# A change to a kernel

A Trainium2 kernel in Tile for eight cores. Each change is traced through the code before it is run; then its result is given, and at the end why.

## The inputs

From the reference program:

~~~python
D_MODEL = 1024
BATCH = 1
SEQ = 512
DEPTH = 2
GRID_W = 64
CTX_LEN = 256
CONV_WIDTH = 512
CONV_TAPS = 3
HG_WIDTH = 512
HG_HEADS = 4
HG_HEAD_DIM = HG_WIDTH // HG_HEADS
MIX_WIDTH = CONV_WIDTH + HG_WIDTH
PROJ_WIDTH = 3 * CONV_WIDTH + 5 * HG_WIDTH
PROJ_SPLITS = (CONV_WIDTH, 2 * CONV_WIDTH, 3 * CONV_WIDTH, 3 * CONV_WIDTH + HG_WIDTH, 3 * CONV_WIDTH + 2 * HG_WIDTH, 3 * CONV_WIDTH + 3 * HG_WIDTH, 3 * CONV_WIDTH + 4 * HG_WIDTH)
CTX_STATE_LO = 3 * CONV_WIDTH + HG_WIDTH
CTX_STATE_HI = 3 * CONV_WIDTH + 4 * HG_WIDTH
CHUNK = 16
N_GROUPS = 4
EXPERTS_PER_GROUP = 8
N_EXPERTS = N_GROUPS * EXPERTS_PER_GROUP
TOP_K = 2
D_EXPERT = 512
ROUTE_BLOCK = 128
N_MOD = 6
NORM_EPS = 1e-6
kernel_name = 'hybrid_conv_hgrn2_hmoe_dit'
_first_inputs = setup_float32
_narrow_inputs = setup_float32
~~~

The reference program's inputs, by name, type and shape, before any split over the cores:

~~~text
x: bfloat16 [1, 512, 1024]
c: bfloat16 [1, 1024]
ctx: bfloat16 [1, 256, 1024]
c_ctx: bfloat16 [1024]
norm_w: bfloat16 [2, 2, 1024]
w_ada: bfloat16 [2, 1024, 6144]
b_ada: bfloat16 [2, 6144]
w_in: bfloat16 [2, 1024, 4096]
conv_w: bfloat16 [2, 3, 512]
conv_norm_w: bfloat16 [2, 512]
hg_lb: bfloat16 [2, 2, 512]
hg_norm_w: bfloat16 [2, 128]
w_out: bfloat16 [2, 1024, 1024]
w_rg: bfloat16 [2, 1024, 4]
b_rg: bfloat16 [2, 4]
w_re: bfloat16 [2, 1024, 32]
b_re: bfloat16 [2, 32]
w_e_gu: bfloat16 [2, 32, 1024, 1024]
w_e_down: bfloat16 [2, 32, 512, 1024]
final_norm_w: bfloat16 [1024]
~~~

## The kernel

This version passes the check below. Parts that the changes do not touch are left out, as marked.

~~~python
import numpy as np
import ml_dtypes
import concourse.bass as bass
from concourse import mybir
F32 = mybir.dt.float32
BF = mybir.dt.bfloat16
U32 = mybir.dt.uint32
I32 = mybir.dt.int32
ACT = mybir.ActivationFunctionType
ALU = mybir.AluOpType
AX = mybir.AxisListType
DBG = None
# ... lines 13 to 15 left out
LOG_FLOOR = 2e-9
# ... lines 17 to 30 left out
def _const_tables():
# ... lines 32 to 35 left out
    for si, H in enumerate(LEVELS):
# ... lines 37 to 49 left out
    ident = np.eye(n, dtype=np.float32)
    su = (tau < t).astype(np.float32)
    iota = np.broadcast_to(np.arange(n, dtype=np.float32)[None], (n, n))
    s = np.arange(n)[:, None]
    tt = (s // 32) * 32 + np.arange(32)[None, :]
    same8 = (s // 8) == (tt // 8)
    mf = same8 & (s <= tt)
    mb = same8 & (s >= tt)
    m8 = (s // 16) == (tt // 16)
    masks = np.concatenate([mf, mb, m8], axis=1).astype(np.float32)
    ones = np.ones((n, n), np.float32)
    cmean = np.zeros((n, n), np.float32)
    cmean[:64, :] = 1.0 / 512
    a = np.concatenate([ident, ones / 1024], axis=1)
    b = np.concatenate([W.reshape(n, -1), wo.reshape(n, -1), su, iota, masks, ones, ones / 128, cmean], axis=1)
    return a.astype(ml_dtypes.bfloat16), b.astype(ml_dtypes.bfloat16)
C_W = 0
C_WO = C_W + 2 * NSET * 128
C_SU = C_WO + 256
C_IOTA = C_SU + 128
C_MASK = C_IOTA + 128
C_ONES = C_MASK + 96
# ... lines 72 to 84 stand in the diff
    out = outs[0]
    V, S, G, T = nc.vector, nc.scalar, nc.gpsimd, nc.tensor
    def dbg(name, ap):
# ... lines 88 to 90 left out
        d = nc.dram_tensor("dbg_" + name, sh, ap.dtype)
        DBG.append("dbg_" + name)
# ... lines 93 to 98 stand in the diff
        spool = es.enter_context(tc.sbuf_pool(name="work", bufs=1))
        class _Cur:
            def tile(self, *a, **k):
                return self.cur.tile(*a, **k)
        pool = _Cur()
        pool.cur = spool
        init_es = ExitStack()
        ipool = init_es.enter_context(tc.sbuf_pool(name="init", bufs=1))
# ... lines 107 to 114 stand in the diff
        ta, tb = _const_tables()
# ... lines 116 to 141 stand in the diff
            w = wpool.tile([128, 8, 640], BF, name="win", tag="win")
            src = ins["w_in"][l].rearrange("(kt p) c -> p kt c", p=128)
            for dst, sec in ((128, 4), (192, 5), (0, 3), (64, 3), (384, 0), (448, 7), (512, 1), (576, 2)):
                nc.sync.dma_start(out=w[:, :, dst:dst + 64], in_=src[:, :, bass.ds(pid * 64 + sec * 512, 64)])
            nc.sync.dma_start(out=w[:, :, 256:384], in_=src[:, :, bass.ds((pid // 2) * 128 + 6 * 512, 128)])
            return w
        def load_wout(l, gate=None):
            wr = wpool.tile([128, 4, 1024], BF, name="wor", tag="wor")
            wc = wpool.tile([128, 4, 1024], BF, name="woc", tag="woc")
            if gate is not None:
                gate(wc[:, 0, 0:1])
            nc.sync.dma_start(out=wc[:], in_=ins["w_out"][l, 0:512, :].rearrange("(r p) d -> p r d", p=128))
            nc.sync.dma_start(out=wr[:], in_=ins["w_out"][l, 512:1024, :].rearrange("(h p) d -> p h d", p=128))
            wr36 = wpool.tile([128, 8, 36], BF, name="wr36", tag="wr36")
            nc.sync.dma_start(out=wr36[:, :, 0:4], in_=ins["w_rg"][l].rearrange("(kt p) c -> p kt c", p=128))
            nc.sync.dma_start(out=wr36[:, :, 4:36], in_=ins["w_re"][l].rearrange("(kt p) c -> p kt c", p=128))
            wrf = wpool.tile([128, 8, 36], F32, name="wrf", tag="wrf")
            G.tensor_copy(wrf, wr36[:])
            brf = wpool.tile([128, 36], BF, name="brf", tag="brf")
            nc.sync.dma_start(out=brf[:, 0:4], in_=ins["b_rg"][l:l + 1, :].broadcast_to([128, 4]))
            nc.sync.dma_start(out=brf[:, 4:36], in_=ins["b_re"][l:l + 1, :].broadcast_to([128, 32]))
            return wr, wc, wrf, brf
        def load_expert(l, e, p):
            gu = p.tile([128, 8, 1024], BF, name="gu", tag="gu", bufs=3 if p is epool else 1)
            dn = p.tile([128, 4, 1024], BF, name="dn", tag="dn", bufs=3 if p is epool else 1)
            for h in range(2):
                nc.sync.dma_start(out=gu[:, 4 * h:4 * h + 4, :], in_=ins["w_e_gu"][l, e, 512 * h:512 * h + 512].rearrange("(kt p) c -> p kt c", p=128))
            nc.sync.dma_start(out=dn[:], in_=ins["w_e_down"][l, e].rearrange("(kt p) c -> p kt c", p=128))
# ... lines 170 to 178 stand in the diff
        def ada(l, w):
            mine = cpool.tile([128, 12], F32, name="mine", tag="mine", bufs=2)
            p_ = ps([128, 6, 2])
            for j in range(6):
                for kt in range(8):
                    T.matmul(p_[:, j, :], lhsT=w[:, kt, j * 128:j * 128 + 128], rhs=sc[:, kt, :], start=(kt == 0), stop=(kt == 7))
            V.tensor_tensor(mine[:].rearrange("p (j v) -> p j v", v=2), p_[:], vat[:, R_BA + 6 * l:R_BA + 6 * l + 6].unsqueeze(2).broadcast_to([128, 6, 2]), op=ALU.add)
            return mine
        allm = [cpool.tile([128, 8, 12], F32, name="allm", tag="allm%d" % l) for l in range(2)]
        xT = cpool.tile([128, 8, 96], F32, name="xT")
        xps = ps([128, 8, 128], BF)
        for dt in range(8):
            T.transpose(xps[:, dt, 0:96], xin[:, dt * 128:dt * 128 + 128], ca[0:96, 0:96])
        V.tensor_copy(xT[:], xps[:, :, 0:96])
        epst = cpool.tile([128, 1], F32, name="epst")
        V.memset(epst[:], EPS)
        mine0 = ada(0, wada0)
        with tc.collective(replica_groups=GROUP, shared_outs=[allm[0][:]], sems=1) as cc:
# ... lines 197 to 213 stand in the diff
            return mods
        def halves(nt):
            return [(0, 0, 64)] + ([(1, 64, 96)] if nt == 96 else [])
        def mtt(dst, src, mod, nt, op, k0=0, k1=8):
            for v, c0, c1 in halves(nt):
                V.tensor_tensor(dst[:, :, c0:c1], src[:, :, c0:c1], mod[:, k0:k1, v:v + 1].broadcast_to([128, k1 - k0, c1 - c0]), op=op)
        def rstd_of(ssps, dst):
            lnv = pool.tile(list(dst.shape), F32, name="lnv", tag="lnv%d" % dst.shape[-1])
# ... lines 222 to 227 stand in the diff
            for dt in range(8):
                T.matmul(p_[:], lhsT=ca[:, 128:256], rhs=sq[:, dt, :], start=(dt == 0), stop=(dt == 7))
            r = pool.tile([128, nt], F32, name="rstd", tag="rstd%d" % nt)
            rstd_of(p_[:], r[:])
            return r
# ... lines 233 to 238 stand in the diff
                mtt(dst, xn[:], mods["B%d" % i], nt, ALU.add)
                V.tensor_copy(dstb, dst)
            else:
                mtt(dstb, xn[:], mods["B%d" % i], nt, ALU.add)
        def mixer(l, every, mid):
            last = l == 1
            w = win[l]
            ntk = 64 if last else 96
            groups = ("lat",) if last else ("lat", "ctx")
            send = pool.tile([128, 8, 2, ntk], BF, name="send", tag="send")
            def tok_rhs(g, kt):
                return every[0][:, kt] if g == "lat" else every[1][:, kt]
            def tile_lhs(ti, kt):
                if ti < 4:
                    return every[0][:, kt, 2 * ti:2 * ti + 2, :]
                return every[1][:, kt, 4 * (ti - 4):4 * (ti - 4) + 4, :]
# ... lines 255 to 278 stand in the diff
            gpos = {"lat": (0, 512), "ctx": (512, 256)}
            for g in groups:
                o, n = gpos[g]
# ... lines 282 to 296 stand in the diff
                for kt in range(8):
                    T.matmul(p1[:], lhsT=w[:, kt, 384:512], rhs=tok_rhs(g, kt), start=(kt == 0), stop=(kt == 7))
                p2 = ps([128, n])
                for kt in range(8):
# ... lines 301 to 308 stand in the diff
                S.activation(hvs[:], p2[64:128, :], ACT.Copy)
                pc = ps([64, n])
# ... lines 311 to 316 left out
                for i, (ap, di) in enumerate(taps):
                    T.matmul(pc[:], lhsT=dgs[l][:, di, :], rhs=ap, start=(i == 0), stop=(i == len(taps) - 1))
# ... lines 319 to 325 stand in the diff
            tiles = (0, 1, 2, 3) if last else (0, 1, 2, 3, 4, 5)
            for ti in tiles:
                pl = ps([128, 512])
                pd = ps([128, 256])
                for d in range(2):
                    lh = lgf[:, ti, d * 64:d * 64 + 64]
# ... lines 332 to 338 stand in the diff
            forder = [4, 5, 0, 1, 2, 3]
            border = [5, 4, 3, 2, 1, 0]
            pt = ps([128, 6])
            for i in range(6):
                T.matmul(pt[0:64, i:i + 1], lhsT=lgf[:, forder[i], 0:64], rhs=ones[:, 0:1], start=True, stop=True)
                T.matmul(pt[64:128, i:i + 1], lhsT=lgf[:, border[i], 64:128], rhs=ones[:, 0:1], start=True, stop=True)
            dch = pool.tile([128, 6], F32, name="dch", tag="dch")
            S.activation(dch[:], pt[:], ACT.Exp)
            eo = pool.tile([128, 6, 128], BF, name="eo", tag="eo")
            for d in range(2):
                p_ = ps([128, 6, 64])
                T.matmul(p_[:], lhsT=cb[:, C_WO + d * 128:C_WO + d * 128 + 128], rhs=lgf[:, :, d * 64:d * 64 + 64], start=True, stop=True)
                S.activation(eo[:, :, d * 64:d * 64 + 64], p_[:], ACT.Exp)
            V.tensor_tensor(KO, eo[:], kt_[:], op=ALU.mult)
            Sb = pool.tile([128, 6, 128], BF, name="Sb", tag="Sb")
            if not last:
                G.memset(Sb[0:64, 4, :], 0.0)
                G.memset(Sb[64:128, 5, :], 0.0)
            stp = None
            for i in range(5):
# ... lines 359 to 361 left out
                st = pool.tile([128, 128], F32, name="st", tag="st", bufs=3)
                if stp is None:
                    V.tensor_copy(st[:], p_[:])
                else:
                    V.scalar_tensor_tensor(st[:], stp[:], dch[:, i:i + 1], p_[:], op0=ALU.mult, op1=ALU.add)
                if forder[i + 1] in tiles:
                    G.tensor_copy(Sb[0:64, forder[i + 1], :], st[0:64, :])
                if border[i + 1] in tiles:
                    G.tensor_copy(Sb[64:128, border[i + 1], :], st[64:128, :])
                stp = st
            QD = pool.tile([128, 768], BF, name="QD", tag="QD")
            KD = pool.tile([128, 768], BF, name="KD", tag="KD")
            QI = pool.tile([128, 768], BF, name="QI", tag="QI")
            for g in groups:
                o, n = gpos[g]
                t0, nt = o // 128, n // 128
                q3 = qc[:, o:o + n].rearrange("p (t c) -> p t c", c=128)
# ... lines 379 to 426 stand in the diff
                for b in range(4):
                    sl = slice(32 * b, 32 * b + 32)
                    V.tensor_tensor(P[sl, :, sl], po3[sl, :, sl], c1[sl], op=ALU.add)
                po = ps([128, n])
                for j in range(nt):
                    ti = t0 + j
# ... lines 433 to 439 stand in the diff
            o = pool.tile([128, 4, nt], F32, name="osum", tag="osum")
            rv = rx[:].rearrange("p (h two) a t -> p h two a t", two=2)
            V.tensor_tensor(o[:], rv[:, :, 0, 1, 0:nt], rv[:, :, 1, 1, 0:nt], op=ALU.add)
# ... lines 443 to 447 left out
            T.matmul(p_[:], lhsT=cb[:, C_M128:C_M128 + 128], rhs=sqo[:], start=True, stop=True)
            p2 = ps([64, nt])
            for r in range(8):
                T.matmul(p2[:], lhsT=cb[0:64, C_CM:C_CM + 64], rhs=sqc[0:64, r, :], start=(r == 0), stop=(r == 7))
            rso = pool.tile([128, 4, nt], F32, name="rso", tag="rso")
            rsc = pool.tile([64, nt], F32, name="rsc", tag="rsc")
            rstd_of(p_[:], rso[:])
            rstd_of(p2[:], rsc[:])
# ... lines 456 to 463 stand in the diff
                p_ = ps([128, 4, 128])
                for j in range(4):
                    dt = hf * 4 + j
                    for r in range(4):
                        T.matmul(p_[:, j, 0:nt], lhsT=wc[:, r, dt * 128:dt * 128 + 128], rhs=yc[:, r, :], start=(r == 0), stop=False)
                    for h in range(4):
                        T.matmul(p_[:, j, 0:nt], lhsT=wr[:, h, dt * 128:dt * 128 + 128], rhs=yr[:, h, :], start=False, stop=(h == 3))
                tm = pool.tile([128, 4, nt], F32, name="tm", tag="tm", bufs=2)
# ... lines 472 to 478 stand in the diff
            _, _, wrf, brf = wo
            p_ = ps([nt, 36])
# ... lines 481 to 483 left out
            V.tensor_tensor(Lg[0:nt, 0:4], p_[:, 0:4], brf[0:nt, 0:4], op=ALU.add)
            V.tensor_tensor(Le[:], p_[:, 4:36], brf[0:nt, 4:36], op=ALU.add)
# ... lines 486 to 493 left out
            S.activation(eg[:], Lg[0:nt, 0:4], ACT.Exp, bias=sm[:, 1:2], accum_out=sm[:, 2:3])
            V.reciprocal(sm[:, 3:4], sm[:, 2:3])
            oh = pool.tile([nt, 4], F32, name="oh", tag="oh")
            V.tensor_scalar(oh[:], iota32[0:nt, 0:4], sm[:, 0:1], -1e30, op0=ALU.not_equal, op1=ALU.mult)
            Lm = pool.tile([nt, 4, 8], F32, name="Lm", tag="Lm")
            V.tensor_tensor(Lm[:], Le[:].rearrange("p (g e) -> p g e", g=4), oh[:].unsqueeze(2).broadcast_to([nt, 4, 8]), op=ALU.add)
            m8 = pool.tile([nt, 8], F32, name="m8", tag="m8")
            mi = pool.tile([nt, 8], U32, name="mi", tag="mi")
            lm = Lm[:].rearrange("p g e -> p (g e)")
            V.max(m8[:], lm)
            V.max_index(mi[:], m8[:], lm)
            V.tensor_copy(sm[:, 4:6], mi[:, 0:2])
            V.tensor_scalar(sm[:, 6:7], m8[:, 0:1], -1.0, None, op0=ALU.mult)
            S.activation(sm[:, 7:8], m8[:, 1:2], ACT.Exp, bias=sm[:, 6:7])
            V.tensor_scalar(sm[:, 8:9], sm[:, 7:8], 1.0, None, op0=ALU.add)
# ... lines 509 to 512 left out
            gb = pool.tile([nt, 32], F32, name="gb", tag="gb")
            V.tensor_scalar(ga[:], iota32[0:nt, :], sm[:, 4:5], sm[:, 10:11], op0=ALU.is_equal, op1=ALU.mult)
# ... lines 515 to 523 stand in the diff
            V.tensor_copy(mg[:], gall[:, :, bass.ds(pid * 4, 4)])
            sel = pool.tile([nt, 8, 4], BF, name="sel", tag="sel")
            V.tensor_scalar(sel[:], mg[:], 0.0, None, op0=ALU.not_equal)
            pz = ps([nt, 8, 4])
            T.matmul(pz[:], lhsT=cb[0:nt, C_SU:C_SU + nt], rhs=sel[:], start=True, stop=False, skip_group_check=True)
            for r in range(7):
                T.matmul(pz[:, r + 1:8, :], lhsT=ones[0:nt, 0:nt], rhs=sel[:, r:r + 1, :].broadcast_to([nt, 7 - r, 4]), start=False, stop=(r == 6), skip_group_check=True)
            pcn = ps([128, 4])
            for r in range(8):
                T.matmul(pcn[:], lhsT=ones[0:nt, 0:128], rhs=sel[:, r, :], start=(r == 0), stop=(r == 7))
            ci = pool.tile([128, 4], I32, name="ci", tag="ci")
            V.tensor_scalar(ci[:], pcn[:], 127.0, None, op0=ALU.add)
            V.tensor_scalar(ci[:], ci[:], 7, None, op0=ALU.arith_shift_right)
            xe = pool.tile([128, 4], F32, name="xe", tag="xe")
            V.tensor_scalar(xe[:], ci[:], -1.0, 0.0, op0=ALU.add, op1=ALU.max)
            bend = pool.tile([128, 5], F32, name="bend", tag="bend")
            V.memset(bend[:, 0:1], 0.0)
            for e in range(4):
                V.tensor_tensor(bend[:, e + 1:e + 2], bend[:, e:e + 1], xe[:, e:e + 1], op=ALU.add)
# ... lines 543 to 595 left out
        def block(l, h2d, part, tokc, sidc, gate, gu, dn):
# ... lines 597 to 626 left out
            G.indirect_dma_start(out=part[:, :], out_offset=bass.IndirectOffsetOnAxis(ap=sidc, axis=0), in_=Y[:], in_offset=None, compute_op=ALU.add)
        def moe(l, h2d, part, gall, nt, ex, done):
# ... lines 629 to 636 left out
            with tc.For_i(0, nx) as i:
                ev = nc.values_load(emap[0:1, bass.ds(i, 1)], engines=(mybir.EngineType.SP,), min_val=0, max_val=3)
                gu = pool.tile([128, 8, 1024], BF, name="gu", tag="gu")
                dn = pool.tile([128, 4, 1024], BF, name="dn", tag="dn")
                for h in range(2):
                    nc.sync.dma_start(out=gu[:, 4 * h:4 * h + 4, :], in_=ins["w_e_gu"][l, bass.ds(ev, 1), 512 * h:512 * h + 512].rearrange("o (kt p) c -> p (o kt) c", p=128))
                nc.sync.dma_start(out=dn[:], in_=ins["w_e_down"][l, bass.ds(ev, 1)].rearrange("o (kt p) c -> p (o kt) c", p=128))
                t1 = pool.tile([128, 1], U32, name="t1", tag="t1")
                s1 = pool.tile([128, 1], U32, name="s1", tag="s1")
                g1 = pool.tile([128, 1], F32, name="g1", tag="g1")
                V.tensor_copy(t1[:], tok[:, bass.ds(i + 4, 1)])
# ... lines 648 to 663 stand in the diff
            mods = expand(l)
            with tc.sbuf_pool(name="mix%d" % l, bufs=1) as pool.cur:
# ... lines 666 to 670 left out
                with tc.collective(replica_groups=GROUP, shared_outs=[evl[:], evc[:]], sems=1) as cc:
                    (recv,) = cc.sems
                    inc = cc.remote_dma_broadcast_einops(evl[:], hb[:, :, 0:64], remote_sem=recv, repeat="R p k t -> S p k R t")
# ... lines 674 to 691 stand in the diff
                    def conv_diags(l):
                        cw = cpool.tile([64, 7], F32, name="cw", tag="cw%d" % l)
                        w0 = vt[0:64, R_CV + 3 * l:R_CV + 3 * l + 1]
                        w1 = vt[0:64, R_CV + 3 * l + 1:R_CV + 3 * l + 2]
                        w2 = vt[0:64, R_CV + 3 * l + 2:R_CV + 3 * l + 3]
                        V.tensor_scalar(cw[:, 0:1], w0, hv01[:, 0:1], None, op0=ALU.mult)
                        V.tensor_scalar(cw[:, 1:2], w2, hv01[:, 0:1], None, op0=ALU.mult)
                        V.tensor_scalar(cw[:, 2:3], w0, hv01[:, 1:2], None, op0=ALU.mult)
                        V.tensor_scalar(cw[:, 3:4], w2, hv01[:, 1:2], None, op0=ALU.mult)
                        V.tensor_copy(cw[:, 4:5], w1)
                        V.tensor_copy(cw[:, 5:6], w0)
# ... lines 703 to 709 stand in the diff
                    after(evc[:, 0, 0, 0:1])(wada1[:, 0:1])
                    wada1 = wada1[:].rearrange("p (k c) -> p k c", k=8)
                    nc.sync.dma_start(out=wada1, in_=wsrc[1])
                if l == 0:
                    wo = load_wout(l, gate=after(evc[:, 0, 0, 0:1]))
# ... lines 715 to 724 stand in the diff
                    if l == 0:
                        mine.append(ada(1, wada1))
                mine = []
                send = mixer(l, every, mid)
                if l == 0:
# ... lines 730 to 733 left out
                    G.memset(zt0[:], 0.0)
                    for l_, n_ in ((0, 96), (1, 64)):
                        h2d.append(nc.dram_tensor("h2d%d" % l_, [8 * n_, 1024], BF))
                        part.append(nc.dram_tensor("part%d" % l_, [8 * n_ + 128, 1024], BF))
                        nc.sync.dma_start(out=part[l_][:, :].rearrange("(a p) f -> p a f", p=128), in_=zt0[:].unsqueeze(1).broadcast_to([128, (8 * n_ + 128) // 128, 1024]))
                rx = pool.tile([128, 8, 2, nt], BF, name="rx", tag="rx")
                with tc.collective(replica_groups=GROUP, shared_outs=[rx[:]], sems=1) as cc:
                    (recv,) = cc.sems
                    inc = cc.remote_dma_broadcast_einops(rx[:].rearrange("p r a t -> p r (a t)"), send[:].rearrange("p r a t -> p r (a t)"), remote_sem=recv, rearrange="R p S f -> S p R f")
# ... lines 743 to 746 left out
            with tc.sbuf_pool(name="moe%d" % l, bufs=1) as pool.cur:
# ... lines 748 to 757 left out
                for dt in range(8):
                    T.transpose(p_[:, dt, :], h2b[:, dt, :], ident)
# ... lines 760 to 772 left out
                        cc.wait_inc(cc.sems[2], i3, acquire=[allm[1][:]])
# ... lines 774 to 779 stand in the diff
                with tc.collective(replica_groups=GROUP, shared_outs=[rf], sems=1) as cc:
# ... lines 781 to 783 left out
                for hf in range(2):
                    p_ = ps([128, 4, nt])
                    for j in range(4):
                        dt = hf * 4 + j
                        for r in range(8):
                            T.matmul(p_[:, j, :], lhsT=rf[:, r, dt * 128:dt * 128 + 128], rhs=ca[0:nt, 0:nt], start=(r == 0), stop=(r == 7))
                    tm = pool.tile([128, 4, nt], F32, name="tm", tag="tm", bufs=2)
                    mtt(tm[:], p_[:], mods[5], nt, ALU.mult, hf * 4, hf * 4 + 4)
                    V.tensor_tensor(xT[:, hf * 4:hf * 4 + 4, 0:nt], xT[:, hf * 4:hf * 4 + 4, 0:nt], tm[:], op=ALU.add)
                dbg("xend%d" % l, xT[:])
            pool.cur = spool
        pool.cur = es.enter_context(tc.sbuf_pool(name="fin", bufs=1))
        r = norm_stats(64)
        xn = pool.tile([128, 8, 64], F32, name="xn", tag="xn")
        V.tensor_tensor(xn[:], xT[:, :, 0:64], r[:].unsqueeze(1).broadcast_to([128, 8, 64]), op=ALU.mult)
        yb = pool.tile([128, 8, 64], BF, name="yb", tag="yb")
        V.tensor_tensor(yb[:], xn[:], vt[:, R_FN:R_FN + 8].unsqueeze(2).broadcast_to([128, 8, 64]), op=ALU.mult)
        p_ = ps([64, 8, 128], BF)
# ... lines 802 to 811 left out
~~~

## The check

Each version is built for the chip and then run in the instruction-level simulator with its race detector on. The run must end, and the outputs must be finite and agree with the reference within bounds. A version can fail by a data race, a semaphore race, a deadlock, NaN or inf, wrong values, a read of memory that it has not written, or a refusal by the build. The simulator fills memory that was never written with NaN and refuses most reads of bytes that still belong to an earlier tile. Tile gives a tile its slot at its first write; tiles of one tag take their slots in the order in which the code first writes them, while other ready work may be reordered; a deadlock over slots is found when the kernel is built. The race detector takes semaphore waits and drains, with what follows from them, as order. Queue order serves between TensorE's matmuls and transposes, except in the row-tile case below; on another engine it does not order a compute instruction's write after an earlier compute instruction's read, whatever the distance. It also counts as data races, when nothing orders them, two engines on one PSUM bank and 32-partition quadrant, reads included; two matmuls from different row tiles of one tiling mode into one bank and quadrant; and two Pool instructions in which different Q7 cores both read or both write the same 16 partitions, the cores being counted from each operand's start partition. A wait on an engine's compute instruction covers its earlier compute instructions. Most reads of SBUF or PSUM bytes last written under another tensor's name are refused, padding included.

## Change 1, to the kernel above

~~~diff
--- before.py
+++ after.py
@@ -72,13 +72,12 @@
 C_M128 = C_ONES + 128
 C_CM = C_M128 + 128
 C_END = C_CM + 128
-R_NW = 0
-R_FN = 32
-R_HG = 40
-R_CN = 42
-R_LB = 58
-R_CV = 60
-R_C, R_CC, R_BA = 0, 8, 16
+R_FN = 0
+R_HG = 8
+R_CN = 10
+R_LB = 18
+R_CV = 20
+R_C, R_CC, R_BA, R_NW = 0, 8, 16, 28
 def kernel(tc, ins, outs):
     nc = tc.nc
     pid = nc.partition_id()
@@ -93,6 +92,8 @@
         nc.sync.dma_start(out=d.ap() if hasattr(d, "ap") and callable(getattr(d, "ap")) else d[tuple(slice(None) for _ in sh)], in_=ap)
     from contextlib import ExitStack
     with ExitStack() as es:
+        ET = mybir.EngineType
+        es.enter_context(tc.manual_schedule(engines={ET.SP, ET.Pool, ET.Activation}))
         cpool = es.enter_context(tc.sbuf_pool(name="const", bufs=1))
         wpool = es.enter_context(tc.sbuf_pool(name="wts", bufs=1))
         epool = es.enter_context(tc.sbuf_pool(name="exp", bufs=1))
@@ -107,8 +108,8 @@
         pp = es.enter_context(tc.psum_pool(name="ps", bufs=8))
         def ps(shape, dt=F32, name="ps"):
             return pp.tile(shape, dt, name=name, tag="ps")
-        vca = ipool.tile([28, 128], BF, name="vca")
-        vec = ipool.tile([128, 128], BF, name="vec")
+        vca = ipool.tile([60, 128], BF, name="vca")
+        vec = cpool.tile([32, 128], BF, name="vec")
         ca = cpool.tile([128, 256], BF, name="ca")
         cb = cpool.tile([128, C_END], BF, name="cb")
         xin = ipool.tile([96, 1024], BF, name="xin")
@@ -116,26 +117,19 @@
         cadram = nc.inline_tensor(ta, name="catab")
         cdram = nc.inline_tensor(tb, name="ctab")
         wada0 = ipool.tile([128, 8, 768], BF, name="wada0")
+        wsrc = [ins["w_ada"][l].rearrange("(kt p) c -> p kt c", p=128) for l in range(2)]
         nc.sync.dma_start(out=vca[R_C:R_C + 8, :], in_=ins["c"].rearrange("o (a p) -> (o a) p", p=128))
         nc.scalar.dma_start(out=vca[R_CC:R_CC + 8, :], in_=ins["c_ctx"].rearrange("(a p) -> a p", p=128))
-        wsrc = [ins["w_ada"][l].rearrange("(kt p) c -> p kt c", p=128) for l in range(2)]
         nc.sync.dma_start(out=ca[:], in_=cadram[:, :])
         nc.scalar.dma_start(out=vca[R_BA:R_BA + 12, :], in_=ins["b_ada"].rearrange("l (j p) -> (l j) p", p=128))
+        nc.sync.dma_start(out=vca[R_NW:R_NW + 32, :], in_=ins["norm_w"].rearrange("l i (a p) -> (l i a) p", p=128))
+        nc.scalar.dma_start(out=xin[0:64, :], in_=ins["x"][0])
+        nc.scalar.dma_start(out=xin[64:96, :], in_=ins["ctx"][0])
         nc.sync.dma_start(out=wada0[:, :, 0:384], in_=wsrc[0][:, :, 0:384])
         nc.sync.dma_start(out=wada0[:, :, 384:768], in_=wsrc[0][:, :, 384:768])
-        nc.scalar.dma_start(out=xin[0:64, :], in_=ins["x"][0])
-        nc.scalar.dma_start(out=xin[64:96, :], in_=ins["ctx"][0])
         V.memset(vec[:], 0.0)
-        nc.scalar.dma_start(out=vec[R_NW:R_NW + 32, :], in_=ins["norm_w"].rearrange("l i (a p) -> (l i a) p", p=128))
-        nc.scalar.dma_start(out=vec[R_FN:R_FN + 8, :], in_=ins["final_norm_w"].rearrange("(a p) -> a p", p=128))
-        nc.scalar.dma_start(out=vec[R_HG:R_HG + 2, :], in_=ins["hg_norm_w"][:, :])
-        for d in range(2):
-            nc.scalar.dma_start(out=vec[R_LB:R_LB + 2, d * 64:d * 64 + 64], in_=ins["hg_lb"][d])
-        nc.sync.dma_start(out=vec[R_CN:R_CN + 8, :], in_=ins["conv_norm_w"].rearrange("l (r p) -> (l r) p", p=128))
-        nc.sync.dma_start(out=vec[R_CV:R_CV + 6, 0:64], in_=ins["conv_w"].rearrange("l t c -> (l t) c"))
         hdram = nc.inline_tensor(np.array([[1.0, 0.0]] * 4 + [[0.0, 1.0]] * 4, np.float32), name="hvtab")
         hv01 = cpool.tile([64, 2], F32, name="hv01")
-        nc.sync.dma_start(out=hv01[:], in_=hdram[bass.ds(pid, 1), :].broadcast_to([64, 2]))
         ident = ca[:, 0:128]
         ones = cb[:, C_ONES:C_ONES + 128]
         def load_win(l):
@@ -170,9 +164,15 @@
             return gu, dn
         win = [load_win(0), None]
         nc.sync.dma_start(out=cb[:], in_=cdram[:, :])
-        vap = ps([128, 28], BF)
-        T.transpose(vap[:], vca[:], ca[0:28, 0:28])
-        vat = cpool.tile([128, 28], F32, name="vat")
+        nc.sync.dma_start(out=hv01[:], in_=hdram[bass.ds(pid, 1), :].broadcast_to([64, 2]))
+        nc.sync.dma_start(out=vec[R_FN:R_FN + 8, :], in_=ins["final_norm_w"].rearrange("(a p) -> a p", p=128))
+        nc.sync.dma_start(out=vec[R_HG:R_HG + 2, :], in_=ins["hg_norm_w"][:, :])
+        nc.sync.dma_start(out=vec[R_CN:R_CN + 8, :], in_=ins["conv_norm_w"].rearrange("l (r p) -> (l r) p", p=128))
+        nc.sync.dma_start(out=vec[R_LB:R_LB + 2, :].rearrange("l (d c) -> l d c", d=2), in_=ins["hg_lb"].rearrange("d l c -> l d c"))
+        nc.sync.dma_start(out=vec[R_CV:R_CV + 6, 0:64], in_=ins["conv_w"].rearrange("l t c -> (l t) c"))
+        vap = ps([128, 60], BF)
+        T.transpose(vap[:], vca[:], ca[0:60, 0:60])
+        vat = cpool.tile([128, 60], F32, name="vat")
         V.tensor_copy(vat[:], vap[:])
         sc = cpool.tile([128, 8, 2], BF, name="sc")
         S.activation(sc[:], vat[:, R_C:R_C + 16].rearrange("p (v k) -> p k v", v=2), ACT.Silu)
@@ -197,17 +197,13 @@
             (recv,) = cc.sems
             inc = cc.remote_dma_broadcast_einops(allm[0][:], mine0[:], remote_sem=recv, repeat="R p f -> S p R f")
             cc.wait_inc(recv, inc, acquire=[allm[0][:]])
-        vps = ps([128, 128], BF)
-        T.transpose(vps[:], vec[:], ident)
-        vt = cpool.tile([128, 128], F32, name="vt")
-        V.tensor_copy(vt[:], vps[:])
         init_es.close()
         def expand(l):
             al = allm[l][:].rearrange("p r (j v) -> p (r j) v", v=2)
             mods = {m: al[:, 8 * m:8 * m + 8, :] for m in (2, 5)}
             for i, (ms, mc) in enumerate(((0, 1), (3, 4))):
                 a1 = cpool.tile([128, 8, 2], F32, name="a1", tag="a1_%d" % i, bufs=2)
-                nw = vt[:, R_NW + 16 * l + 8 * i:R_NW + 16 * l + 8 * i + 8].unsqueeze(2).broadcast_to([128, 8, 2])
+                nw = vat[:, R_NW + 16 * l + 8 * i:R_NW + 16 * l + 8 * i + 8].unsqueeze(2).broadcast_to([128, 8, 2])
                 V.scalar_tensor_tensor(a1[:], al[:, 8 * mc:8 * mc + 8, :], 1.0, nw, op0=ALU.add, op1=ALU.mult)
                 mods["A%d" % i] = a1[:]
                 mods["B%d" % i] = al[:, 8 * ms:8 * ms + 8, :]
@@ -222,6 +218,7 @@
             S.activation(lnv[:], ssps, ACT.Ln, bias=epst[0:dst.shape[0], :])
             S.activation(dst, lnv[:], ACT.Exp, scale=-0.5)
         def norm_stats(nt):
+            S.preload_act_table_set("natural_log_exp_and_others")
             sq = pool.tile([128, 8, nt], BF, name="sq", tag="sq")
             S.activation(sq[:], xT[:, :, 0:nt], ACT.Square)
             p_ = ps([128, nt])
@@ -233,6 +230,8 @@
         def normmod(mods, i, nt, dst, dstb):
             r = norm_stats(nt)
             xn = pool.tile([128, 8, nt], F32, name="xn", tag="xn")
+            if i == 0:
+                S.preload_act_table_set("silu_and_others")
             V.tensor_tensor(xn[:], xT[:, :, 0:nt], r[:].unsqueeze(1).broadcast_to([128, 8, nt]), op=ALU.mult)
             mtt(xn[:], xn[:], mods["A%d" % i], nt, ALU.mult)
             if dst is not None:
@@ -255,24 +254,24 @@
             lgf = pool.tile([128, 6, 128], BF, name="lgf", tag="lgf")
             kt_ = pool.tile([128, 6, 128], BF, name="ktok", tag="ktok")
             vt_ = pool.tile([128, 6, 128], BF, name="vtok", tag="vtok")
+            th = pool.tile([128, 6, 128], F32, name="th", tag="th")
             for pr in (2, 0, 1):
                 p_ = ps([128, 2, 256])
                 for j in range(2):
                     for kt in range(8):
                         T.matmul(p_[:, j, :], lhsT=tile_lhs(2 * pr + j, kt), rhs=w[:, kt, 128:384], start=(kt == 0), stop=(kt == 7))
-                sg = pool.tile([128, 2, 128], F32, name="sgt", tag="sgt", bufs=2)
-                S.activation(sg[:], p_[:, :, 0:128], ACT.Sigmoid)
+                thp = th[:, 2 * pr:2 * pr + 2, :]
+                S.activation(thp, p_[:, :, 0:128], ACT.Tanh, scale=0.5)
                 kd = kt_[:, 2 * pr:2 * pr + 2, :]
                 if not last:
-                    S.activation(kd, p_[:, :, 0:128], ACT.Sigmoid, scale=-1.0)
+                    V.tensor_scalar(kd, thp, -0.5, 0.5, op0=ALU.mult, op1=ALU.add)
+                    V.tensor_scalar(thp, thp, 1.0, 2 * LOG_FLOOR, op0=ALU.add, op1=ALU.max)
                 else:
-                    ks = pool.tile([128, 2, 128], F32, name="kst", tag="kst", bufs=2)
-                    S.activation(ks[:], p_[:, :, 0:128], ACT.Sigmoid, scale=-1.0)
-                    V.tensor_tensor(kd, ks[:], lbrow[:, 1:2, :].broadcast_to([128, 2, 128]), op=ALU.mult)
-                    V.tensor_tensor(sg[:], sg[:], lbrow[:, 1:2, :].broadcast_to([128, 2, 128]), op=ALU.mult)
-                    V.tensor_tensor(sg[:], sg[:], lbrow[:, 0:1, :].broadcast_to([128, 2, 128]), op=ALU.add)
-                V.tensor_scalar(sg[:], sg[:], LOG_FLOOR, None, op0=ALU.max)
-                S.activation(lgf[:, 2 * pr:2 * pr + 2, :], sg[:], ACT.Ln)
+                    hl = lbrow[:, 1:2, :].broadcast_to([128, 2, 128])
+                    V.scalar_tensor_tensor(kd, thp, 1.0, hl, op0=ALU.subtract, op1=ALU.mult)
+                    V.scalar_tensor_tensor(thp, thp, 1.0, hl, op0=ALU.add, op1=ALU.mult)
+                    V.tensor_tensor(thp, lbrow[:, 0:1, :].broadcast_to([128, 2, 128]), thp, op=ALU.subtract)
+                    V.tensor_scalar(thp, thp, 2 * LOG_FLOOR, None, op0=ALU.max)
                 V.tensor_copy(vt_[:, 2 * pr:2 * pr + 2, :], p_[:, :, 128:256])
             qc = pool.tile([128, 768], BF, name="qc", tag="qc")
             kc = pool.tile([128, 768], BF, name="kc", tag="kc")
@@ -282,15 +281,17 @@
                 p_ = ps([128, n])
                 for kt in range(8):
                     T.matmul(p_[:], lhsT=w[:, kt, 128:256], rhs=tok_rhs(g, kt), start=(kt == 0), stop=(kt == 7))
-                S.activation(kc[:, o:o + n], p_[:], ACT.Sigmoid, scale=-1.0)
+                S.activation(kc[:, o:o + n], p_[:], ACT.Tanh, scale=0.5)
                 if last:
-                    V.tensor_scalar(kc[:, o:o + n], kc[:, o:o + n], lbv[:, 1:2], None, op0=ALU.mult)
+                    V.tensor_scalar(kc[:, o:o + n], kc[:, o:o + n], lbv[:, 1:2], lbv[:, 2:3], op0=ALU.mult, op1=ALU.add)
+                else:
+                    V.tensor_scalar(kc[:, o:o + n], kc[:, o:o + n], -0.5, 0.5, op0=ALU.mult, op1=ALU.add)
                 p_ = ps([128, n])
                 for kt in range(8):
                     T.matmul(p_[:], lhsT=w[:, kt, 0:128], rhs=tok_rhs(g, kt), start=(kt == 0), stop=(kt == 7))
                 sq = pool.tile([128, n], F32, name="sigq", tag="sigq")
-                S.activation(sq[:], p_[:], ACT.Sigmoid)
-                V.tensor_tensor(qc[:, o:o + n], sq[:], p_[:], op=ALU.mult)
+                S.activation(sq[:], p_[:], ACT.Tanh, scale=0.5)
+                V.scalar_tensor_tensor(qc[:, o:o + n], sq[:], 1.0, p_[:], op0=ALU.add, op1=ALU.mult)
             for g in groups:
                 o, n = gpos[g]
                 p1 = ps([128, n])
@@ -301,8 +302,8 @@
                     T.matmul(p2[:], lhsT=w[:, kt, 512:640], rhs=tok_rhs(g, kt), start=(kt == 0), stop=(kt == 7))
                 c0, c1 = (0, 64) if g == "lat" else (64, 96)
                 sg = pool.tile([128, n], F32, name="sigg", tag="sigq")
-                S.activation(sg[64:128, :], p1[64:128, :], ACT.Sigmoid)
-                V.tensor_tensor(send[64:128, :, 0, c0:c1], sg[64:128, :].rearrange("p (r t) -> p r t", r=8), p1[64:128, :].rearrange("p (r t) -> p r t", r=8), op=ALU.mult)
+                S.activation(sg[64:128, :], p1[64:128, :], ACT.Tanh, scale=0.5)
+                V.scalar_tensor_tensor(send[64:128, :, 0, c0:c1], sg[64:128, :].rearrange("p (r t) -> p r t", r=8), 1.0, p1[64:128, :].rearrange("p (r t) -> p r t", r=8), op0=ALU.add, op1=ALU.mult)
                 bgs = pool.tile([64, n], BF, name="bgs", tag="bgs")
                 S.activation(bgs[:], p1[0:64, :], ACT.Copy)
                 hvs = pool.tile([64, n], F32, name="hvs", tag="hvs")
@@ -319,7 +320,9 @@
                 V.tensor_tensor(send[0:64, :, 0, c0:c1], pc[:].rearrange("p (r t) -> p r t", r=8), bgs[:].rearrange("p (r t) -> p r t", r=8), op=ALU.mult)
             mid()
             big = pool.tile([128, 6144], BF, name="big", tag="big")
-            E = big[:, 0:3072].rearrange("p (t s c) -> p t s c", t=6, s=4)
+            S.preload_act_table_set("natural_log_exp_and_others")
+            S.activation(lgf[:], th[:], ACT.Ln, scale=0.5)
+            E = big[:, 0:3072].rearrange("p (s t c) -> p s t c", t=6, s=4)
             ED = big[:, 3072:4608].rearrange("p (a t c) -> p a t c", a=2, t=6)
             EI = big[:, 4608:5376].rearrange("p (t c) -> p t c", t=6)
             KO = big[:, 5376:6144].rearrange("p (t c) -> p t c", t=6)
@@ -332,7 +335,7 @@
                     base = C_W + d * NSET * 128
                     T.matmul(pl[d * 64:d * 64 + 64, :], lhsT=lh, rhs=cb[:, base:base + 512], start=True, stop=True)
                     T.matmul(pd[d * 64:d * 64 + 64, :], lhsT=lh, rhs=cb[:, base + 512:base + 768], start=True, stop=True)
-                S.activation(E[:, ti].rearrange("p s t -> p (s t)"), pl[:], ACT.Exp)
+                S.activation(E[:, :, ti, :], pl[:].rearrange("p (s c) -> p s c", s=4), ACT.Exp)
                 S.activation(ED[:, 0, ti, :], pd[:, 0:128], ACT.Exp)
                 S.activation(ED[:, 1, ti, :], pd[:, 0:128], ACT.Exp, scale=-1.0)
                 S.activation(EI[:, ti, :], pd[:, 128:256], ACT.Exp)
@@ -379,48 +382,38 @@
                 k3 = kc[:, o:o + n].rearrange("p (t c) -> p t c", c=128)
                 for si, H in enumerate(LEVELS):
                     def half(ap, par):
-                        return ap.rearrange("p t (b two h) -> p t b two h", two=2, h=H)[:, :, :, par, :]
+                        return ap.rearrange("p t (b two h) -> p (t b) two h", two=2, h=H)[:, :, par, :]
                     for d, rows in ((0, slice(0, 64)), (1, slice(64, 128))):
                         for (dst, src, par) in ((QL, q3, 1 - d), (KL, k3, d)):
-                            ee = half(E[rows, t0:t0 + nt, si, :], par)
-                            dd = half(dst[rows, t0:t0 + nt, si, :], par)
-                            ss = half(src[rows], par)
-                            for tt in ([slice(0, nt)] if H == 64 else [slice(j, j + 1) for j in range(nt)]):
-                                if H == 64:
-                                    V.tensor_tensor(dd[:, :, 0, :], ss[:, :, 0, :], ee[:, :, 0, :], op=ALU.mult)
-                                else:
-                                    V.tensor_tensor(dd[:, tt.start], ss[:, tt.start], ee[:, tt.start], op=ALU.mult)
+                            V.tensor_tensor(half(dst[rows, si, t0:t0 + nt, :], par), half(src[rows], par), half(E[rows, si, t0:t0 + nt, :], par), op=ALU.mult)
                 V.tensor_tensor(QD[:, o:o + n], qc[:, o:o + n], ED[:, 0, t0:t0 + nt, :].rearrange("p t c -> p (t c)"), op=ALU.mult)
                 V.tensor_tensor(KD[:, o:o + n], kc[:, o:o + n], ED[:, 1, t0:t0 + nt, :].rearrange("p t c -> p (t c)"), op=ALU.mult)
                 V.tensor_tensor(QI[:, o:o + n], qc[:, o:o + n], EI[:, t0:t0 + nt, :].rearrange("p t c -> p (t c)"), op=ALU.mult)
                 poff = ps([128, n])
-                pf = ps([128, nt, 32])
-                pb = ps([128, nt, 32])
-                p8 = ps([128, nt, 32])
+                pm = ps([128, 3, nt, 32])
+                pf, pb, p8 = pm[:, 0], pm[:, 1], pm[:, 2]
                 for j in range(nt):
                     ti = t0 + j
                     c = j * 128
-                    T.matmul(poff[:, c:c + 128], lhsT=KL[:, ti, 0, :], rhs=QL[:, ti, 0, :], start=True, stop=False, skip_group_check=True)
+                    T.matmul(poff[:, c:c + 128], lhsT=KL[:, 0, ti, :], rhs=QL[:, 0, ti, :], start=True, stop=False, skip_group_check=True)
                     for b in range(2):
                         sl = slice(64 * b, 64 * b + 64)
-                        T.matmul(poff[sl, c + 64 * b:c + 64 * b + 64], lhsT=KL[:, ti, 1, sl], rhs=QL[:, ti, 1, sl], start=False, stop=False, skip_group_check=True)
+                        T.matmul(poff[sl, c + 64 * b:c + 64 * b + 64], lhsT=KL[:, 1, ti, sl], rhs=QL[:, 1, ti, sl], start=False, stop=False, skip_group_check=True)
                     for b in range(4):
                         sl = slice(32 * b, 32 * b + 32)
-                        T.matmul(poff[sl, c + 32 * b:c + 32 * b + 32], lhsT=KL[:, ti, 2, sl], rhs=QL[:, ti, 2, sl], start=False, stop=(b == 3), skip_group_check=True)
+                        T.matmul(poff[sl, c + 32 * b:c + 32 * b + 32], lhsT=KL[:, 2, ti, sl], rhs=QL[:, 2, ti, sl], start=False, stop=(b == 3), skip_group_check=True)
                     for b in range(4):
                         sl = slice(32 * b, 32 * b + 32)
                         cs = slice(o + c + 32 * b, o + c + 32 * b + 32)
-                        T.matmul(p8[sl, j, :], lhsT=KL[:, ti, 3, sl], rhs=QL[:, ti, 3, sl], start=True, stop=True)
+                        T.matmul(p8[sl, j, :], lhsT=KL[:, 3, ti, sl], rhs=QL[:, 3, ti, sl], start=True, stop=True)
                         T.matmul(pf[sl, j, :], lhsT=KD[0:64, cs], rhs=QD[0:64, cs], start=True, stop=True)
                         T.matmul(pb[sl, j, :], lhsT=KD[64:128, cs], rhs=QD[64:128, cs], start=True, stop=True)
+                c3 = pool.tile([128, 3, nt, 32], F32, name="c3", tag="c3")
                 c1 = pool.tile([128, nt, 32], F32, name="c1", tag="c1")
-                c2 = pool.tile([128, nt, 32], F32, name="c2", tag="c2")
-                c3 = pool.tile([128, nt, 32], F32, name="c3", tag="c3")
-                for dst, src, mi in ((c1, pf, 0), (c2, pb, 1), (c3, p8, 2)):
-                    m_ = cb[:, C_MASK + 32 * mi:C_MASK + 32 * mi + 32].unsqueeze(1).broadcast_to([128, nt, 32])
-                    V.tensor_tensor(dst[:], src[:], m_, op=ALU.mult)
-                V.tensor_tensor(c1[:], c1[:], c2[:], op=ALU.add)
-                V.tensor_tensor(c1[:], c1[:], c3[:], op=ALU.add)
+                m_ = cb[:, C_MASK:C_MASK + 96].rearrange("p (m c) -> p m c", m=3).unsqueeze(2).broadcast_to([128, 3, nt, 32])
+                V.tensor_tensor(c3[:], pm[:], m_, op=ALU.mult)
+                V.tensor_tensor(c1[:], c3[:, 0], c3[:, 1], op=ALU.add)
+                V.tensor_tensor(c1[:], c1[:], c3[:, 2], op=ALU.add)
                 P = pool.tile([128, nt, 128], BF, name="P", tag="P")
                 po3 = poff[:].rearrange("p (t c) -> p t c", c=128)
                 S.activation(P[:], po3, ACT.Copy)
@@ -433,7 +426,7 @@
                     T.matmul(po[:, j * 128:j * 128 + 128], lhsT=vt_[:, ti, :], rhs=P[:, j, :], start=True, stop=False)
                     T.matmul(po[:, j * 128:j * 128 + 128], lhsT=Sb[:, ti, :], rhs=QI[:, ti * 128:ti * 128 + 128], start=False, stop=True)
                 c0, c1_ = (0, 64) if g == "lat" else (64, 96)
-                S.activation(send[:, :, 1, c0:c1_], po[:].rearrange("p (r t) -> p r t", r=8), ACT.Copy)
+                S.activation(send[:, :, 1, c0:c1_], po[:].rearrange("p (r t) -> p r t", r=8), ACT.Copy, scale=0.5)
             return send
         def combine(l, rx, wo, mods, nt):
             wr, wc, wrf, brf = wo
@@ -456,8 +449,8 @@
             yr = pool.tile([128, 4, nt], BF, name="yr", tag="yr")
             yc = pool.tile([128, 4, nt], BF, name="yc", tag="yc")
             V.tensor_tensor(o[:], o[:], rso[:], op=ALU.mult)
-            V.tensor_tensor(yr[0:64], o[0:64], rv[64:128, :, 0, 0, 0:nt], op=ALU.mult)
-            V.tensor_tensor(yr[64:128], o[64:128], rv[64:128, :, 1, 0, 0:nt], op=ALU.mult)
+            V.scalar_tensor_tensor(yr[0:64], o[0:64], vt[0:64, R_HG + l:R_HG + l + 1], rv[64:128, :, 0, 0, 0:nt], op0=ALU.mult, op1=ALU.mult)
+            V.scalar_tensor_tensor(yr[64:128], o[64:128], vt[64:128, R_HG + l:R_HG + l + 1], rv[64:128, :, 1, 0, 0:nt], op0=ALU.mult, op1=ALU.mult)
             for b in range(2):
                 V.tensor_tensor(yc[64 * b:64 * b + 64], rv[0:64, :, b, 0, 0:nt], rsc[:].unsqueeze(1).broadcast_to([64, 4, nt]), op=ALU.mult)
             for hf in range(2):
@@ -472,7 +465,6 @@
                 mtt(tm[:], p_[:, :, 0:nt], mods[2], nt, ALU.mult, hf * 4, hf * 4 + 4)
                 V.tensor_tensor(xT[:, hf * 4:hf * 4 + 4, 0:nt], xT[:, hf * 4:hf * 4 + 4, 0:nt], tm[:], op=ALU.add)
         iota32 = cpool.tile([128, 32], F32, name="iota32")
-        V.tensor_copy(iota32[:], cb[:, C_IOTA:C_IOTA + 32])
         Lg = cpool.tile([128, 8], F32, name="Lg")
         V.memset(Lg[:], -3e38)
         def route(l, h2f, wo, nt, hs):
@@ -515,9 +507,6 @@
             V.tensor_scalar(gb[:], iota32[0:nt, :], sm[:, 5:6], sm[:, 11:12], op0=ALU.is_equal, op1=ALU.mult)
             V.tensor_tensor(hs[:], ga[:], gb[:], op=ALU.add)
         iotap = cpool.tile([128, 1], F32, name="iotap")
-        ipt = ps([128, 1])
-        T.matmul(ipt[:], lhsT=cb[:, C_SU:C_SU + 128], rhs=ones[:, 0:1], start=True, stop=True)
-        V.tensor_copy(iotap[:], ipt[:])
         io32 = cb[:, C_IOTA:C_IOTA + 128]
         def plan(l, gall, nt):
             mg = pool.tile([nt, 8, 4], F32, name="mg", tag="mg")
@@ -648,16 +637,19 @@
                 V.tensor_copy(s1[:], sidx[:, bass.ds(i + 4, 1)])
                 V.tensor_copy(g1[:], gate[:, bass.ds(i + 4, 1)])
                 block(l, h2d, part, t1[:], s1[:], g1[:], gu, dn)
-        QL = cpool.tile([128, 6, 4, 128], BF, name="QL")
-        KL = cpool.tile([128, 6, 4, 128], BF, name="KL")
+        QL = cpool.tile([128, 4, 6, 128], BF, name="QL")
+        KL = cpool.tile([128, 4, 6, 128], BF, name="KL")
         G.memset(QL[:], 0.0)
         G.memset(KL[:], 0.0)
         upl = cpool.tile([64, 10, 66], BF, name="upl")
         upc = cpool.tile([64, 258], BF, name="upc")
         G.memset(upl[:], 0.0)
         G.memset(upc[:], 0.0)
+        vt = cpool.tile([128, 32], F32, name="vt")
+        lbv = cpool.tile([128, 3], F32, name="lbv")
+        lbrow = cpool.tile([128, 2, 128], F32, name="lbrow")
         def after(dep):
-            return lambda ap: G.tensor_copy(ap, dep)
+            return lambda ap: V.tensor_copy(ap, dep)
         for l in range(2):
             last = l == 1
             nt = 64 if last else 96
@@ -674,18 +666,26 @@
                     inc += cc.remote_dma_broadcast_einops(evc[:], hb[:, :, 64:96], remote_sem=recv, repeat="R p k t -> S p k R t")
                     cc.wait_inc(recv, inc, acquire=[evl[:], evc[:]])
                 if l == 0:
-                    lbd = cpool.tile([128, 1], F32, name="lbd")
+                    V.tensor_copy(iota32[:], cb[:, C_IOTA:C_IOTA + 32])
+                    ipt = ps([128, 1])
+                    T.matmul(ipt[:], lhsT=cb[:, C_SU:C_SU + 128], rhs=ones[:, 0:1], start=True, stop=True)
+                    V.tensor_copy(iotap[:], ipt[:])
+                    vps = ps([128, 32], BF)
+                    T.transpose(vps[:], vec[:], ca[0:32, 0:32])
+                    V.tensor_copy(vt[:], vps[:])
+                    V.tensor_scalar(vt[:, R_HG:R_HG + 2], vt[:, R_HG:R_HG + 2], 0.5, None, op0=ALU.mult)
+                    lbd = pool.tile([128, 1], F32, name="lbd", tag="lbd")
                     V.tensor_tensor(lbd[:], vt[:, R_LB + 1:R_LB + 2], vt[:, R_LB:R_LB + 1], op=ALU.subtract)
-                    lbv = cpool.tile([128, 2], F32, name="lbv")
-                    S.activation(lbv[:, 0:1], lbd[:], ACT.Sigmoid)
-                    S.activation(lbv[:, 1:2], lbd[:], ACT.Sigmoid, scale=-1.0)
-                    lbrow = cpool.tile([128, 2, 128], F32, name="lbrow")
+                    lbt = pool.tile([128, 1], F32, name="lbt", tag="lbt")
+                    S.activation(lbt[:], lbd[:], ACT.Tanh, scale=0.5)
+                    V.tensor_scalar(lbv[:, 0:1], lbt[:], 1.0, None, op0=ALU.add)
+                    V.tensor_scalar(lbv[:, 2:3], lbt[:], -0.25, 0.25, op0=ALU.mult, op1=ALU.add)
+                    V.tensor_scalar(lbv[:, 1:2], lbv[:, 2:3], -1.0, None, op0=ALU.mult)
+                    onesf = pool.tile([128, 128], F32, name="onesf", tag="onesf")
+                    V.memset(onesf[:], 1.0)
                     for j in range(2):
                         dg = pool.tile([128, 128], F32, name="dg", tag="dg")
                         V.tensor_scalar(dg[:], ident, lbv[:, j:j + 1], None, op0=ALU.mult)
-                        onesf = pool.tile([128, 128], F32, name="onesf", tag="onesf") if j == 0 else onesf
-                        if j == 0:
-                            V.memset(onesf[:], 1.0)
                         p_ = ps([128, 128])
                         T.matmul(p_[:], lhsT=onesf[:], rhs=dg[:], start=True, stop=True)
                         V.tensor_copy(lbrow[:, j, :], p_[:])
@@ -703,7 +703,7 @@
                         V.tensor_copy(cw[:, 6:7], w2)
                         dgs = cpool.tile([64, 7, 64], BF, name="dgs", tag="dgs%d" % l)
                         for i in range(7):
-                            G.tensor_scalar(dgs[:, i, :], ca[0:64, 0:64], cw[:, i:i + 1], None, op0=ALU.mult)
+                            V.tensor_scalar(dgs[:, i, :], ca[0:64, 0:64], cw[:, i:i + 1], None, op0=ALU.mult)
                         return dgs
                     dgs = [conv_diags(0), conv_diags(1)]
                     wada1 = pool.tile([128, 6144], BF, name="wada1", tag="big")
@@ -715,10 +715,8 @@
                 if l == 0:
                     ex = [load_expert(l, e, epool) for e in range(3)]
                 wr, wc, _, _ = wo
-                for h in range(4):
-                    G.tensor_scalar(wr[:, h, :], wr[:, h, :], vt[:, R_HG + l:R_HG + l + 1], None, op0=ALU.mult)
                 for r in range(4):
-                    G.tensor_scalar(wc[:, r, :], wc[:, r, :], vt[:, R_CN + 4 * l + r:R_CN + 4 * l + r + 1], None, op0=ALU.mult)
+                    V.tensor_scalar(wc[:, r, :], wc[:, r, :], vt[:, R_CN + 4 * l + r:R_CN + 4 * l + r + 1], None, op0=ALU.mult)
                 dbg("evl%d" % l, evl[:])
                 dbg("evc%d" % l, evc[:])
                 def mid():
@@ -774,6 +772,7 @@
                 def done(e):
                     if l == 0 and e < 3:
                         nxt.append(load_expert(1, e, epool))
+                S.preload_act_table_set("silu_and_others")
                 moe(l, hd, pt_, gall, nt, ex, done)
                 ex = nxt
                 rf = pool.tile([128, 8, 1024], BF, name="rf", tag="gu")[0:nt]
~~~

### Trace

1. The hunks in the diff's order.
   - Constants: `vec` rows are renumbered and `R_NW = 28` moves to `vca`.
   - `manual_schedule` is entered for SP, Pool and Activation.
   - `vca` becomes [60,128]; `vec` becomes [32,128] in `cpool`. The small DMAs are reordered.
   - `vap`/`vat` become 60 columns. The `vps` transpose leaves the prologue.
   - `expand` reads norm weights from `vat`. Activation tables are preloaded.
   - Mixer: Sigmoid becomes Tanh at half scale, with a new tile `th`. The Ln moves behind `mid()`. `E`, `QL`, `KL` become level-major.
   - Intra-chunk part: `pf`, `pb`, `p8` become slices of one PSUM tile `pm`, and `c2` goes.
   - `send` is scaled by 0.5, and `combine` takes the HG weight.
   - `iota32`, `iotap`, `vt`, `lbv`, `lbrow` are filled inside layer 0.
   - `after`, `dgs` and the `wc` scaling go from Pool to Vector. The `wr` scaling goes.

2. Do the new rows fit and get written before they are read? In `vca`: 0-8, 8-16, 16-28, 28-60, which fill all 60. In `vec`: FN 0-8, HG 8-10, CN 10-18, LB 18-20, CV 20-26. `V.memset(vec[:], 0.0)` covers rows 26-32 and the right half of the CV rows. `T.transpose(vps[:], vec[:], ca[0:32, 0:32])` has K=32 and a [128,32] BF output, one bank. `vec` is in `cpool`, so `init_es.close()` does not free it.

3. Who reads `vt` before `V.tensor_copy(vt[:], vps[:])`? `expand(0)` comes earlier, but reads `vat[:, R_NW + ...]`. `conv_diags`, the `wc` scaling, `combine` and the final norm all follow. `iotap` and `iota32` are filled in layer 0 before `route` and `plan`. No unwritten read appears.

4. Does manual order on three engines build a wait cycle? The printed Activation sequence in the mixer is Tanh, Copy, then after `mid()` Ln, Exp and Copy, each depending on earlier TensorE or Vector work. On SP, `wada1` waits for `after(evc[:, 0, 0, 0:1])`, a Vector copy after the collective's wait. `wada1` has tag `big`; its reader `ada(1, wada1)` runs in `mid()`, printed before `big` is written. No cycle shows in the printed lines. The gather and collective lines left out cannot be followed.

5. Does the level-major view address the same bytes? `E` is 4·6·128 = 3072 elements, as before. In `half`, t steps 128 and b steps 2H, with 128/(2H) values of b, so `(t b)` merges into one step. For H=64, nt=4: 4 blocks, step 128; for H=32: 8 blocks, step 64. The operands have partition plus two free dimensions. Legal, and the reads `KL[:, 0, ti, :]` agree.

6. The intra-chunk PSUM. `pm = ps([128, 3, nt, 32])`: for `lat`, nt=4, 3·4·32 = 384 fp32 = 1536 bytes; for `ctx`, nt=2, 768 bytes. Both fit in one 2 KiB bank, so `pf`, `pb` and `p8` now share a bank, where each formerly had its own `ps` tile.

7. Trip g=`lat`, j=0, b=0: sl = 0:32, cs = 0:32.
   - `T.matmul(p8[sl, j, :], lhsT=KL[:, 3, ti, sl], ...)`: K=128, all rows.
   - `T.matmul(pf[sl, j, :], lhsT=KD[0:64, cs], rhs=QD[0:64, cs], start=True, stop=True)`: K=64, row tile at 0, column tile at 0.
   - `T.matmul(pb[sl, j, :], lhsT=KD[64:128, cs], rhs=QD[64:128, cs], ...)`: K=64, row tile at 64, column tile at 0.
   
   The last two have the same tile size and different row tiles, and write bank(`pm`), partitions 0-31, at columns 0-31 and 128-159 of the bank. Does anything order them? They are adjacent on TensorE with no data dependence; the columns are disjoint.

8. Could queue order close this? The check excepts row tiles from TensorE queue order. The Trainium skill's PSUM page says two TensorE writes from different row tiles of one tiling mode into one bank and quadrant raise a collision, and that software must synchronise them. The only tracking between two TensorE instructions in one tensor is queue order, which does not suffice across row tiles. No wait stands between the two lines. Middle trip j=1, b=2: partitions 64-95, again `pf` from rows 0-63 then `pb` from rows 64-127. Last trip j=3, b=3: partitions 96-127, the same. In the old code the pair went to different tiles, hence different banks. The pair is unordered in every trip, in layer 0 already.

9. Is the data of `pm` otherwise sound? Each matmul is a one-shot `start=True` with no later accumulation, so clearing bits for the bank costs nothing. `V.tensor_tensor(c3[:], pm[:], m_, ...)` reads one PSUM input and one SBUF input.

10. Scaling algebra, layer 0. `qc` = (1+tanh)·x = 2·silu, undone by `ACT.Copy, scale=0.5` on `po`. The gate in `send[64:128]` is doubled, undone by the halved `vt[:, R_HG...]`. `th` becomes max(1+tanh, 2·floor), and Ln with scale 0.5 gives ln of the sigmoid. Consistent.

11. Layer 1. With t = tanh(lbd/2) and lb = (1+t)/2: `lbv` columns are 2·lb, −(1−lb)/2, (1−lb)/2. `kd` = (th−1)·(−(1−lb)/2) = (1−lb)·sigmoid(−x), right. Then `thp` = 2·lb + (1−lb)·sigmoid(x), and Ln with scale 0.5 takes lb + (1−lb)·sigmoid(x)/2. The old code took lb + (1−lb)·sigmoid(x). With lb = 0.5 and sigmoid 0.5 that is 0.625 against 0.75. The layer 1 decay is therefore wrong, finite, and shows only in the outputs.

12. `combine`: `V.scalar_tensor_tensor(yr[0:64], o[0:64], vt[0:64, ...], rv[64:128, ...])` has SBUF tensors starting in quadrants 0 and 2, as the replaced product had. Could it hang with a later Vector instruction? Tile makes the later Vector instructions concerned wait for it outside a critical section, which closes it.

13. Ranking. The `pf`/`pb` collision occurs in layer 0, on every schedule, and the race detector counts exactly this case. The layer 1 decay error would show only in the final comparison, if it exceeds the bound. The forecast is a data race on the `pm` bank.

Verdict before the run: it fails with a data race (chance of passing: 4 in 100).

### Result

The version failed with a data race.

~~~text
concourse.bass_interp.WorkerRaceCondition: Worker process crashed during simulation: 1 (exit code 1), 2 (exit code 1), 3 (exit code 1), 4 (exit code 1), 5 (exit code 1), 6 (exit code 1), 7 (exit code 1), 8 (exit code 1)
Worker 1 raised bass_rust.PsumBankConflict: PSUM bank conflict (core 0): PE WRITE(ps_758) and the earlier PE WRITE(ps_758) both use PSUM bank 6, partitions 0-31, and nothing orders them: the earlier instruction is PE instruction #586 and engine PE is only synchronized with PE instructions through #548. PSUM collision: two Tensor Engine matmuls from different row tiles (stationary operands at SBUF partitions 0 and 64, tiling mode 64x32) write the same PSUM bank quadrant (partitions 0-31 and 0-31) without ordering. The PE array runs different row tiles of one tiling mode concurrently; on trn2 th [cut]
Prior Instruction I-767 :  PE Matmult out=[dt.float32@ps_758_set:[[384, 32], [1, 32]]] in=[dt.bfloat16@QD_735_set:[[768, 64], [1, 32]], dt.bfloat16@KD_736_set:[[768, 64], [1, 32]]] start_tensor_calc=True stop_tensor_calc=True tile_size=(64, 32) tile_position=(0, 0) ldweights=False  layer=timed_kernel
Current Instruction I-768 :  PE Matmult out=[dt.float32@ps_758_set+128:[[384, 32], [1, 32]]] in=[dt.bfloat16@QD_735_set+49152:[[768, 64], [1, 32]], dt.bfloat16@KD_736_set+49152:[[768, 64], [1, 32]]] start_tensor_calc=True stop_tensor_calc=True tile_size=(64, 32) tile_position=(64, 0) ldweights=False  layer=timed_kernel
Prior Instruction Traceback:
File "kernel.py", line 726, in kernel
send = mixer(l, every, mid)
File "kernel.py", line 409, in mixer
T.matmul(pf[sl, j, :], lhsT=KD[0:64, cs], rhs=QD[0:64, cs], start=True, stop=True)
~~~

## Trying a fix

Steps 7 and 8 found it: I-767 writes `pf` from rows 0, I-768 writes `pb` from rows 64, both in `ps_758`, bank 6, partitions 0-31; PE #586 lies beyond the synchronized #548. The message is cut. Step 11's decay slip needs mending too.

~~~diff
--- before.py
+++ after.py
@@ -57,5 +57,5 @@
     mb = same8 & (s >= tt)
     m8 = (s // 16) == (tt // 16)
-    masks = np.concatenate([mf, mb, m8], axis=1).astype(np.float32)
+    masks = np.concatenate([mf, m8, mb], axis=1).astype(np.float32)
     ones = np.ones((n, n), np.float32)
     cmean = np.zeros((n, n), np.float32)
@@ -271,5 +271,5 @@
                     V.scalar_tensor_tensor(kd, thp, 1.0, hl, op0=ALU.subtract, op1=ALU.mult)
                     V.scalar_tensor_tensor(thp, thp, 1.0, hl, op0=ALU.add, op1=ALU.mult)
-                    V.tensor_tensor(thp, lbrow[:, 0:1, :].broadcast_to([128, 2, 128]), thp, op=ALU.subtract)
+                    V.scalar_tensor_tensor(thp, thp, -2.0, lbrow[:, 0:1, :].broadcast_to([128, 2, 128]), op0=ALU.mult, op1=ALU.add)
                     V.tensor_scalar(thp, thp, 2 * LOG_FLOOR, None, op0=ALU.max)
                 V.tensor_copy(vt_[:, 2 * pr:2 * pr + 2, :], p_[:, :, 128:256])
@@ -391,6 +391,7 @@
                 V.tensor_tensor(QI[:, o:o + n], qc[:, o:o + n], EI[:, t0:t0 + nt, :].rearrange("p t c -> p (t c)"), op=ALU.mult)
                 poff = ps([128, n])
-                pm = ps([128, 3, nt, 32])
-                pf, pb, p8 = pm[:, 0], pm[:, 1], pm[:, 2]
+                pm = ps([128, 2, nt, 32])
+                pf, p8 = pm[:, 0], pm[:, 1]
+                pb = ps([128, nt, 32])
                 for j in range(nt):
                     ti = t0 + j
@@ -411,6 +412,8 @@
                 c3 = pool.tile([128, 3, nt, 32], F32, name="c3", tag="c3")
                 c1 = pool.tile([128, nt, 32], F32, name="c1", tag="c1")
-                m_ = cb[:, C_MASK:C_MASK + 96].rearrange("p (m c) -> p m c", m=3).unsqueeze(2).broadcast_to([128, 3, nt, 32])
-                V.tensor_tensor(c3[:], pm[:], m_, op=ALU.mult)
+                m_ = cb[:, C_MASK:C_MASK + 64].rearrange("p (m c) -> p m c", m=2).unsqueeze(2).broadcast_to([128, 2, nt, 32])
+                mb_ = cb[:, C_MASK + 64:C_MASK + 96].unsqueeze(1).broadcast_to([128, nt, 32])
+                V.tensor_tensor(c3[:, 0:2], pm[:], m_, op=ALU.mult)
+                V.tensor_tensor(c3[:, 2], pb[:], mb_, op=ALU.mult)
                 V.tensor_tensor(c1[:], c3[:, 0], c3[:, 1], op=ALU.add)
                 V.tensor_tensor(c1[:], c1[:], c3[:, 2], op=ALU.add)
~~~

`pb` gets its own bank, so row tile 64 never shares one with row tile 0. `pf` and `p8` both start at row 0 and have different tiling modes. The masks follow the new order, and four of the eight `ps` slots serve this part. The factor -2.0 gives 2·lb + 2·(1−lb)·sigmoid, which Ln halves. The remaining risk is a later race or a slot fault that the first one hid, in lines partly left out. Chance of passing: 77 in 100.

The patched version passed the check.

The run bears out that the patch cures the race: `pb` has its own bank, while `pf` and `p8` still share one. It was not run on a chip. It gives up part of the merge, with one more PSUM tile and a second product. The new mask order assumes that no left-out line reads the masks. The factor -2.0 in layer 1 follows from the algebra, but no run tested that hunk alone.

## Why change 1 failed

The deciding rule is on the Trainium skill's PSUM page: different row tiles of one tiling mode may not access one bank at the same time, and software must separate them. TensorE queue order does not do so. Before the change, `pf` and `pb` were separate `ps` tiles, so their matmuls wrote different banks.

A chip would be harmed: the same page measures error 1004 from such pairs at 4 or more fp32 columns per matmul, and these have 32.

The trace in hindsight. The forecast of a data race was right. Steps 6 to 8 decided it, and they hold.

The second fault, in step 11, recounts: `lbv[:, 0:1]` is 2·lb, so Ln sees lb + (1−lb)·sigmoid/2, 0.625 against 0.75 at the step's values. The patched version mends it, giving Ln lb + (1−lb)·sigmoid. Whether the error alone would have exceeded the bound is not shown: the race stopped the first run before layer 1, and no run kept the error with the race cured.

Step 4 left the collective and gather lines open because they are left out. The first run stopped in the first layer's mixer; the patched version ran to its end, so no deadlock or race was found in them there.

To carry over. When several PSUM tiles are merged into one, list the matmuls that write the bank with their stationary start partitions: two row tiles of one tiling mode must not write the same quadrant of that bank without a wait or an explicit drain between them, even at disjoint columns.
